# A change to a kernel

A Trainium2 kernel in Tile. Each change is traced through the code before it is run; then its result is given, and at the end why.

## The inputs

From the reference program:

~~~python
D_MODEL = 1024
BATCH = 1
SEQ = 1024
DEPTH = 1
DEC_BATCH = 8
DEC_SEQ = 4
PAST_LEN = 2048
PAGE_SIZE = 128
SSM_WIDTH = D_MODEL // 2
SSM_GROUP = 16
N_SSM_GROUPS = SSM_WIDTH // SSM_GROUP
SSM_STATE = 64
SSM_BLOCK = 128
HEAD_DIM = 64
ATTN_WIDTH = D_MODEL - SSM_WIDTH
N_HEADS = ATTN_WIDTH // HEAD_DIM
N_KV_HEADS = 2
GQA_GROUP = N_HEADS // N_KV_HEADS
Q_WIDTH = N_HEADS * HEAD_DIM
KV_WIDTH = N_KV_HEADS * HEAD_DIM
WINDOW = 128
ROPE_THETA = 500000.0
ROPE_DIM = HEAD_DIM // 4
N_MEM = 256
MEM_HEADS = 4
MEM_HEAD_DIM = D_MODEL // MEM_HEADS
D_FF = 2816
RMS_EPS = 1e-6
IN_WIDTH = SSM_WIDTH + Q_WIDTH + 2 * KV_WIDTH
NEG_INF = -1e30
kernel_name = "hymba_s5_swa_sink_macaron_memory_step"
_first_inputs = setup_inputs
_narrow_inputs = setup_inputs
~~~

The reference program's inputs, by name, type and shape:

~~~text
x_prompt: float32 [1, 1024, 1024]
x_sample: float32 [8, 4, 1024]
state_ssm_re: float32 [8, 32, 64]
state_ssm_im: float32 [8, 32, 64]
cache_swa_k: float32 [8, 128, 2, 64]
cache_swa_v: float32 [8, 128, 2, 64]
cache_mem_k: float32 [8, 256, 4, 256]
cache_mem_v: float32 [8, 256, 4, 256]
mem_prompt: float32 [1, 256, 1024]
ffn1_pre_g: float32 [1024]
ffn1_w_gate: float32 [1024, 2816]
ffn1_w_up: float32 [1024, 2816]
ffn1_w_down: float32 [2816, 1024]
ffn1_post_g: float32 [1024]
mix_pre_g: float32 [1024]
w_in: float32 [1024, 1280]
ssm_a_re: float32 [32, 64]
ssm_a_im: float32 [32, 64]
ssm_log_step: float32 [32]
ssm_b_re: float32 [32, 64, 16]
ssm_b_im: float32 [32, 64, 16]
ssm_c_re: float32 [32, 16, 64]
ssm_c_im: float32 [32, 16, 64]
ssm_d: float32 [512]
ssm_w_glu: float32 [512, 512]
ssm_b_glu: float32 [512]
attn_sinks: float32 [8]
ssm_out_g: float32 [512]
attn_out_g: float32 [512]
w_out: float32 [1024, 1024]
mix_post_g: float32 [1024]
mem_norm_g: float32 [1024]
w_mem_q: float32 [1024, 1024]
w_mem_k: float32 [1024, 1024]
w_mem_v: float32 [1024, 1024]
w_mem_o: float32 [1024, 1024]
xa_pre_g: float32 [1024]
xa_post_g: float32 [1024]
ffn2_pre_g: float32 [1024]
ffn2_w_gate: float32 [1024, 2816]
ffn2_w_up: float32 [1024, 2816]
ffn2_w_down: float32 [2816, 1024]
ffn2_post_g: float32 [1024]
~~~

## The kernel

This version passes the check below. Parts that the changes do not touch are left out, as marked.

~~~python
import math
import concourse.bass as bass
import concourse.tile as tile
from concourse import mybir
F32 = mybir.dt.float32
F32R = mybir.dt.float32r
I32 = mybir.dt.int32
AF = mybir.ActivationFunctionType
ALU = mybir.AluOpType
AX = mybir.AxisListType
PSUM = bass.MemoryType.PSUM
NT = 352
NP = 1024
NTOK = 1056
NH = 22
EPS = 1e-6
ORDER = (2, 0, 1)
P_ATT, P_SSM, P_U, P_GLU, P_MEM = 0, 10000, 20000, 25000, 30000
MAGIC = 12582912.0
PASSES = ((0, 0), (0, 1), (1, 0))
F_A = (0, 0, 1, 1)
G_FFN1_PRE, G_FFN1_POST, G_MIX_PRE, G_MIX_POST, G_XA_PRE, G_XA_POST, G_FFN2_PRE, G_FFN2_POST, G_MEM, G_CAT = range(10)
SP_W, SP_WS, SP_M, SP_C, SP_CS, SP_COS, SP_SIN, SP_N = 0, 64, 192, 320, 464, 592, 720, 848
def decoder_step(tc, a, o):
    nc = tc.nc
    v, sc, gp, pe, sy = nc.vector, nc.scalar, nc.gpsimd, nc.tensor, nc.sync
    def pool(name, side):
        return tc.alloc_tile_pool(name=name, bufs=1, side=side, reuse_waits="tile")
# ... lines 29 to 31 left out
    pbase = tc.alloc_tile_pool(name="pbase", bufs=1, space=PSUM)
    ps = [tc.alloc_tile_pool(name="psum", bufs=1, space=PSUM)]
# ... lines 34 to 36 left out
    def X(t, shape=(128, 8, NT), dtype=F32R):
        return xp[0].tile(list(shape), dtype, name=f"X{t}", tag=f"X{t}", bufs=2)
    def R(tag, shape, bufs=1, dtype=F32, p=None):
        return (p or rp[0]).tile(list(shape), dtype, name=tag, tag=tag, bufs=bufs)
    def K(i):
        return kp_.tile([128, 2816], F32, name=f"K{i}", tag=f"K{i}", bufs=1)
    def K8(i):
        return K(i).rearrange("p (k n) -> p k n", n=NT)
    def Q(n=NT):
        return sm.tile([128, NT], F32, name="q", tag="q", bufs=3)[:, :n]
    def S(n=NT):
        return sm.tile([128, NT], F32, name="sq", tag="sq", bufs=2)[:, :n]
    def tiny(w=8, tag="ti", bufs=12):
        return sm.tile([128, 8], F32, name=tag, tag=tag, bufs=bufs)[:, :w]
    turn = [ps[0]] * 6
    def bank():
        turn.append(turn.pop(0))
        return turn[-1].tile([128, 512], F32, name="mm", tag="mm", bufs=turn.count(turn[-1]))
    def pbank():
        return pbase.tile([128, 512], F32, name="px", tag="px", bufs=2)
    def wbank(tag, bufs=1):
        return ps[0].tile([128, 512], F32, name=tag, tag=tag, bufs=bufs)
    def at(base):
        tc.cur_priority = base
    def cload(p, name, shape):
        t = p.tile(shape, F32, name="c_" + name)
        sy.dma_start(t, a[name])
        return t
    def scratch(name, shape):
        return tc.dram_tile(shape, F32, name=name)
    def stage(src, raw=None, width=1024):
        if raw is None:
            raw = wp.tile([128, 1024], F32, name="raw", tag="raw", bufs=2)[:, :width]
        sy.dma_start(raw, src)
        return raw
    def loadw(src, raw=None, width=1024):
        if raw is None:
            raw = stage(src, width=width)
        w = wp.tile([128, 2, 1024], F32R, name="w", tag="w", bufs=6)[:, :, :width]
        sc.activation(w[:, 0], raw, AF.Copy)
        v.tensor_sub(w[:, 1], raw, w[:, 0].bitcast(F32))
        return w
    def mm3(p, w, col, x, k, first, last, n=NT):
        for i, (wa, xa) in enumerate(PASSES):
            pe.matmul(p, w[:, wa, col:col + 128], x[xa][:, k, :n],
                      start=first and i == 0, stop=last and i == 2)
    def total(n=NT):
        return sm.tile([128, NT], F32, name="tot", tag="tot", bufs=2)[:, :n]
    def addsq(tot, c, first, n=NT, eng=v):
        q = tot if first else S(n)
        sc.activation(q, c, AF.Square)
        if not first:
            eng.tensor_add(tot, tot, q)
    def sqsum(chunks, n=NT, eng=v):
        tot = total(n)
        for i, c in enumerate(chunks):
            addsq(tot, c, i == 0, n, eng)
        return tot
    def rsqrt(ms, y, t):
        v.tensor_scalar(y.bitcast(I32), ms.bitcast(I32), -0.5, float(0x5F1FFFF9), op0=ALU.mult, op1=ALU.add)
        v.scalar_tensor_tensor(t, y, -0.703952253, y, op0=ALU.mult, op1=ALU.mult)
        v.tensor_mul(t, t, ms)
        v.scalar_tensor_tensor(y, t, 0.703952253 * 2.38924456, y, op0=ALU.add, op1=ALU.mult)
        v.tensor_mul(t, y, y)
        v.tensor_mul(t, t, ms)
        v.tensor_scalar(ms, t, 0.375, -1.25, op0=ALU.mult, op1=ALU.add)
        v.tensor_mul(t, t, ms)
        v.scalar_tensor_tensor(y, t, 1.875, y, op0=ALU.add, op1=ALU.mult)
    def column(n):
        nb = -(-n // 128)
        w = -(-n // nb)
        return w, [min(m * w, n - w) for m in range(nb)]
    def spread_out(p, r, n):
        w, starts = column(n)
        for m, j in enumerate(starts):
            pe.matmul(p[:, 8 + j:8 + j + w], r[:w, m:m + 1].to_broadcast([w, 128]), ident[:w, :w],
                      start=True, stop=True)
        return p[:, 8:8 + n]
    def rstd(tot, n=NT, factor=1.0, tag="y", bufs=2, cols=None, p=None):
        w, starts = column(n)
        p = pbank() if p is None else p
        for m, j in enumerate(starts):
            pe.matmul(p[:w, m:m + 1], tot[:, j:j + w], ones[:, 0:1], start=True, stop=True)
        nb = len(starts)
        ms, r, t = tiny(nb), tiny(nb) if cols is None else cols, tiny(nb)
        v.tensor_scalar(ms[:w], p[:w, 0:nb], factor, EPS, op0=ALU.mult, op1=ALU.add)
        rsqrt(ms[:w], r[:w], t[:w])
        y = sm.tile([128, NT], F32, name=tag, tag=tag, bufs=bufs)[:, :n]
        sc.activation(y, spread_out(p, r, n), AF.Copy)
        return y
    def rstd_wide(tot, tag="y", bufs=2):
        p = pbank()[:, :NT]
        y = sm.tile([128, NT], F32, name=tag, tag=tag, bufs=bufs)
        pe.matmul(p, ones, tot, start=True, stop=True)
        v.tensor_scalar(tot, p, 1.0, EPS, op0=ALU.mult, op1=ALU.add)
        rsqrt(tot, y, S())
        return y
    def rstd_last(chunks):
        w, starts = column(NT)
        ps_ = [pbank(), pbank(), bank()]
        for k, c in enumerate(chunks):
            q = S()
            sc.activation(q, c, AF.Square)
            for p, j in zip(ps_, starts):
                pe.matmul(p[:w, 0:1], q[:, j:j + w], ones[:, 0:1], start=k == 0, stop=k == len(chunks) - 1)
        ms, r, t = tiny(3), tiny(3), tiny(3)
        for m, p in enumerate(ps_):
# ... lines 144 to 146 left out
    def split(x, hi, lo):
        sc.activation(hi, x, AF.Copy)
        v.tensor_sub(lo, x, hi.bitcast(F32))
    def gain(i, k):
        return gains[:, i * 8 + k:i * 8 + k + 1]
    def normed(x, gi, rs, hi, lo):
        t = Q()
        v.scalar_tensor_tensor(t, x, gi, rs, op0=ALU.mult, op1=ALU.mult)
        split(t, hi, lo)
    def half(hi, lo, h, gi, k):
        sc.activation(hi[:, k], h[:, k], AF.Copy, scale=gain(gi, k))
        v.scalar_tensor_tensor(lo[:, k], h[:, k], gain(gi, k), hi[:, k].bitcast(F32),
                               op0=ALU.mult, op1=ALU.subtract)
    def halves(t, h, gi):
        hi, lo = X(t), X(t)
        for k in range(8):
            half(hi, lo, h, gi, k)
        return hi, lo
    def pre_rstd(h, eng=v):
        return rstd(sqsum([h[:, k] for k in range(8)], eng=eng), tag="rs", bufs=3)
    def prenorm(t, h, gi, wide=False):
        hi, lo, tot = X(t), X(t), total()
        for k in range(8):
            half(hi, lo, h, gi, k)
            addsq(tot, h[:, k], k == 0)
        return hi, lo, (rstd_wide if wide else rstd)(tot, tag="rs", bufs=3)
    def postnorm(y, gi, resid, wide=False, last=False):
        ch = [y[:, k] for k in range(8)]
        rs = rstd_last(ch) if last else (rstd_wide if wide else rstd)(sqsum(ch))
        for k in range(8):
            v.scalar_tensor_tensor(y[:, k], y[:, k], gain(gi, k), rs, op0=ALU.mult, op1=ALU.mult)
            v.tensor_add(y[:, k], resid(k), y[:, k])
    def hidden(bufs):
        return R("hid", [128, 2, 2, NT], bufs, F32R)
    def gate_up(x, w, out):
        pg, pu = bank(), bank()
        for p, ww in ((pg, w[0]), (pu, w[1])):
            for k in range(8):
                mm3(p[:, :NT], ww, k * 128, x, k, k == 0, k == 7)
        s = R("sg", [128, NT], 2)
        v.tensor_mul(s, pg[:, :NT], x[2])
        sc.activation(s, s, AF.Silu)
        v.tensor_mul(s, s, pu[:, :NT])
        sc.dma_start(out, s)
    def down(wd, h, y, parts, rs=None, filler=lambda: None):
        for c0, n in parts:
            p = [bank() if c < 6 else pbank() for c in range(n)]
            for k in range(0, NH, 2):
# ... lines 195 to 200 left out
                else:
                    raw = wp.tile([128, 1024], F32, name="raw", tag="raw", bufs=2)
# ... lines 203 to 219 left out
    def slot(dtype=F32R):
        return xp[0].tile([128, 4, NT], dtype, name="xq", tag="xq", bufs=8)
# ... lines 222 to 224 left out
        def halves_of(name, x, to=None):
            hi, lo = to or (slot(), slot())
            sc.activation(hi, x, AF.Copy)
            v.tensor_sub(lo, x, hi.bitcast(F32))
            ops[name] = (hi, lo)
        def both(x):
            return x[:, 0:4], x[:, 4:8]
# ... lines 232 to 244 left out
    def pair_weights(src, j, raws, free):
# ... lines 246 to 250 left out
        def halves_of(name, x):
            if not free:
                w = wp.tile([128, 2, 2, 512], F32R, name="w", tag="w", bufs=6)
                free.extend((w[:, 0], w[:, 1]))
            w = ops[name] = free.pop(0)
            sc.activation(w[:, 0], x, AF.Copy)
            v.tensor_sub(w[:, 1], x, w[:, 0].bitcast(F32))
# ... lines 258 to 269 left out
    def pair_products(w, x, out, c21):
        def product(p, a_, b_, start):
            for k in range(4):
                for i, (wa, xa) in enumerate(PASSES):
                    pe.matmul(p, w[a_][:, wa, k * 128:k * 128 + 128], x[b_][xa][:, k],
                              start=start and k == 0 and i == 0, stop=k == 3 and i == 2, skip_group_check=True)
        pa, pb, pd = (bank()[:, :NT] for _ in range(3))
        p1, u, z = R("sg", [128, NT], 2), Q(), Q()
        product(pa, "a11", "b11", True)
        sc.activation(p1, pa, AF.Copy)
        yield
        product(pb, "a12", "b21", True)
        v.tensor_add(out[:, 0], p1, pb)
        product(pa, "s2", "t2", False)
        sc.activation(u, pa, AF.Copy)
        product(pd, "s1", "t1", True)
        product(pa, "s3", "t3", False)
        sc.activation(z, pa, AF.Copy)
# ... lines 288 to 294 left out
    def pair_gate_up(x, wg, wu, hs, home, filler=lambda: None):
        gs = K8(home).rearrange("p (i k) n -> p i k n", i=2)
        free, prev = [], None
        def raws(n):
            if n % 2:
                return [R("raw2", [128, 1024], 2) for _ in range(2)]
            return [wp.tile([128, 1024], F32, name="raw", tag="raw", bufs=2) for _ in range(2)]
        def finish(n, steps, h):
            next(steps)
            j, g = n // 2, gs[:, n // 2 % 2]
            if n % 2 == 0:
                sc.activation(g[:, 0:3], g[:, 0:3], AF.Silu)
            else:
                v.tensor_mul(h[:, 0:3], h[:, 0:3], g[:, 0:3])
                for i in range(2):
                    sc.dma_start(hs[i][:, 2 * j:2 * j + 2], h[:, 1:3] if i else h[:, 0::3])
            filler()
# ... lines 312 to 327 left out
    def norm_in_place(y, gi):
        rs = rstd_wide(sqsum([y[:, k] for k in range(8)]))
        for k in range(8):
            v.scalar_tensor_tensor(y[:, k], y[:, k], gain(gi, k), rs, op0=ALU.mult, op1=ALU.mult)
    def by_chunk(src):
        def get(k):
            x = total()
            sy.dma_start(x, src[:, k])
            return x
        return get
    gains = cload(const, "gains", [128, 88])
    r0 = wp.tile([128, 1024], F32, name="raw", tag="raw", bufs=2)
    def load_r0(i):
        sy.dma_start(r0[:, 512 * i:512 * i + 512], a["wg1"][0][:, 512 * i:512 * i + 512])
    def load_x(i, src, between=None):
        x = K8(i)
        for k in range(0, 8, 2):
            sy.dma_start(x[:, k:k + 2], src[:, k:k + 2])
            if between and k == 0:
                between()
        return x
    load_r0(0)
    raws = [r0]
    xr = {ORDER[0]: load_x(ORDER[0], a["xT"][ORDER[0]], lambda: load_r0(1))}
    k3 = K(3)
    raws += [stage(a["wu1"][0])] + [stage(a[n][1], k3[:, 1024 * i:1024 * i + 1024]) for i, n in enumerate(("wg1", "wu1"))]
    ident = cload(const, "ident", [128, 128])
    ones = const.tile([128, 128], F32, name="ones")
    v.memset(ones, 1.0 / 1024)
    rho = const.tile([128, 32], F32, name="rho")
# ... lines 358 to 365 left out
    def memory_kv(L):
        def half():
            return wp.tile([128, 2, 1024], F32R, name="w", tag="w", bufs=6).rearrange(
                "p a (b n) -> p (a b) n", n=256)
        hi, lo = half(), half()
        tot = sm.tile([128, NT], F32, name="tot", tag="tot", bufs=2)[:, :256]
        for f in range(2):
            raw = wp.tile([128, 1024], F32, name="raw", tag="raw", bufs=2).rearrange("p (k n) -> p k n", n=256)
            sy.dma_start(raw, a["memT"][:, 4 * f:4 * f + 4])
            for i in range(4):
                k = 4 * f + i
                sc.activation(hi[:, k], raw[:, i], AF.Copy, scale=gain(G_MEM, k))
                v.scalar_tensor_tensor(lo[:, k], raw[:, i], gain(G_MEM, k), hi[:, k].bitcast(F32),
                                       op0=ALU.mult, op1=ALU.subtract)
# ... lines 380 to 384 left out
        rc = const.tile([128, 2], F32, name="rc")
        rs = rstd(tot, 256, cols=rc)
        for c in range(8):
            w = loadw(a["w_mem_k"][c])
# ... lines 389 to 408 left out
    def ssm_prep():
        B = K(3)
        pos = [0]
        def take(n):
            r = B[:, pos[0]:pos[0] + n]
            pos[0] += n
            assert pos[0] <= 2816
            return r
        def tt(out, x, y, op=ALU.mult):
            v.tensor_tensor(out, x, y, op)
        def stt(out, x, s, y, op0, op1):
            v.scalar_tensor_tensor(out, x, s, y, op0=op0, op1=op1)
        def ts(out, x, s1, s2=None, op0=ALU.mult, op1=None):
            if s2 is None:
                v.tensor_scalar(out, x, s1, None, op0=op0)
            else:
                v.tensor_scalar(out, x, s1, s2, op0=op0, op1=op1)
        s1 = take(1)
        lre, lim = take(288), take(288)
        LR = lre.rearrange("p (g j) -> p g j", j=9)
        LI = lim.rearrange("p (g j) -> p g j", j=9)
        tbc, tbs = take(224), take(224)
        TBC = tbc.rearrange("p (k g) -> p k g", g=32)
        TBS = tbs.rearrange("p (k g) -> p k g", g=32)
# ... lines 433 to 449 left out
        def phase1():
# ... lines 451 to 475 left out
            S_ = [(-1) ** i / math.factorial(2 * i + 1) for i in range(8)][::-1]
            C_ = [(-1) ** i / math.factorial(2 * i) for i in range(9)][::-1]
# ... lines 478 to 540 left out
            R = s0[:, :256].rearrange("p (g b) -> p g b", b=8)
            Q = s0[:, 256:].rearrange("p (g b) -> p g b", b=8)
# ... lines 543 to 547 left out
        def double(T, tmp, k, gs, n):
            m = 1 << k
            bc, bs = (t[:, k, gs][:, None, :, None].to_broadcast([128, 2, n, m]) for t in (TBC, TBS))
            u = tmp[:, :2 * n * m].rearrange("p (z g m) -> p z g m", z=2, m=m)
            tt(T[:, :, :, m:2 * m], T[:, :, :, :m], bc)
            tt(u, T[:, :, :, :m], bs)
            tt(T[:, 0, :, m:2 * m], T[:, 0, :, m:2 * m], u[:, 1], ALU.subtract)
            tt(T[:, 1, :, m:2 * m], T[:, 1, :, m:2 * m], u[:, 0], ALU.add)
        def small_tables():
            pos[0] = base
            T = take(1024).rearrange("p (z g c) -> p z g c", z=2, c=16)
            tmp = take(512)
            v.memset(T[:, 0, :, 0], 1.0)
            v.memset(T[:, 1, :, 0], 0.0)
            for k in range(4):
                double(T, tmp, k, slice(0, 32), 32)
            for q in range(8):
                sc.dma_start(t16[q], T[:, :, 4 * q:4 * q + 4])
            sy.dma_start(t0[0], t16[0])
        def tables(q):
            pos[0] = base
            T = take(1024).rearrange("p (z g c) -> p z g c", z=2, c=128)
            tmp = take(512)
            if q < 7:
                sy.dma_start(t0[(q + 1) % 2], t16[q + 1])
            sc.activation(T[:, :, :, 0:16], t0[q % 2], AF.Copy)
            for k in range(4, 7):
                double(T, tmp, k, slice(4 * q, 4 * q + 4), 4)
            for i in range(4):
                sc.dma_start(spd[4 * q + i][:, SP_COS:SP_COS + 256].rearrange("p (z c) -> p z c", z=2), T[:, :, i])
        def groups(q):
# ... lines 579 to 582 left out
            bb, bb2, t64 = (take(64).rearrange("p (g h) -> p g h", h=16) for _ in range(3))
            gs = slice(4 * q, 4 * q + 4)
            cr = cre[:, gs][:, :, None].to_broadcast([128, 4, 16])
            ci = cim[:, gs][:, :, None].to_broadcast([128, 4, 16])
# ... lines 587 to 596 left out
            def j4(x, n):
                return x.rearrange("p g (j h) -> p g j h", h=16)[:, :, :n]
            for i in (0, 2):
                g = 4 * q + i
                def hb(x, n):
                    return x[:, i:i + 2][:, :, None, :].to_broadcast([128, 2, n, 16])
                def jb(x, n):
                    return x[:, g:g + 2, 0:n][:, :, :, None].to_broadcast([128, 2, n, 16])
# ... lines 605 to 609 left out
                tt(wt, wt, t2[:, :, 0:128], ALU.subtract)
                sc.activation(t2[0:64, :, 0:128], clx[0:64, :, 16:144], AF.Copy, scale=-1.0)
                sp = spp[g // 2]
                sc.dma_start(sp[:, :, SP_C:SP_C + 144], clx)
# ... lines 614 to 620 left out
                sc.activation(w8[:, :, 0:128], p3, AF.Copy)
                sc.activation(w8[:, :, 128:192], p3[:, :, 0:64], AF.Copy, scale=-1.0)
                sc.dma_start(sp[:, :, SP_W:SP_W + 192], w8)
                p = pbank()
                for n in range(2):
                    pe.matmul(p[:16, 128 * n:128 * n + 128], bb[:, i + n], clx[:, n, 0:128], start=True, stop=True)
                kp = sm.tile([128, 256], F32, name="kp", tag="tot", bufs=2)
                sc.activation(kp[:16], p[:16, 0:256], AF.Copy)
# ... lines 629 to 645 left out
    def post1(t, y, x=None):
        res = by_chunk(a["xT"][t]) if x is None else lambda k: x[:, k]
        postnorm(y, G_FFN1_POST, res)
        sc.dma_start(hd[0][t], y)
    def pre1(t, y):
        mid[t] = prenorm(t, y, G_MIX_PRE)
    def pre1_late(t, y, rs):
        mid[t] = halves(t, y, G_MIX_PRE) + (rs,)
    ta, tb, tc_ = ORDER
    h1 = [scratch(f"h1_{t}", [128, NH, NT]) for t in range(3)]
    w = wp.tile([128, 2, 1024], F32R, name="w", tag="w", bufs=6)
    for i in range(2):
        c = slice(512 * i, 512 * i + 512)
        sc.activation(w[:, 0, c], r0[:, c], AF.Copy)
        v.tensor_sub(w[:, 1, c], r0[:, c], w[:, 0, c].bitcast(F32))
    xa = halves(ta, xr[ta], G_FFN1_PRE)
    pre = [w] + [loadw(None, r) for r in raws[1:]]
    xa += (pre_rstd(xr[ta]),)
    prep = ssm_prep()
    def step(n=1):
        for _ in range(n):
            next(prep, None)
    for j in range(NH):
        ws = pre[2 * j:2 * j + 2] if j < 2 else (loadw(a["wg1"][j]), loadw(a["wu1"][j]))
        gate_up(xa, ws, h1[2][:, j])
        if j in (5, 9, 13, 17):
            step()
        if j == 3:
            for t in (tb, tc_):
                xr[t] = load_x(t, a["xT"][t])
                norm_in_place(xr[t], G_FFN1_PRE)
    y = K8(ta)
    down_steps = iter([1, 0] * 7)
    down(a["wd1"], h1[2], y, ((0, 8),), xa[2], lambda: step(next(down_steps, 0)))
    ops = pair_operands(xr[tb], xr[tc_], tc_, ta)
    seen, late = [], []
    def between():
        seen.append(1)
        if len(seen) == 12:
            post1(ta, y)
            late.append(pre_rstd(y))
        elif len(seen) > 0:
            step(2)
    pair_gate_up(ops, a["wg1"], a["wu1"], h1[:2], tb, between)
    xp[0].release()
    xp[0] = pool("x1b", "left")
    pre1_late(ta, y, late[0])
    for i, t in enumerate((tb, tc_)):
        y = K8((tc_, tb)[i])
        down(a["wd1"], h1[i], y, (((0, 8),), ((0, 4), (4, 4)))[i], filler=lambda: step(F_A[3]))
        if i:
            for _ in prep:
                pass
        marks[t] = tc.cur_priority
        post1(t, y, load_x((ta, 3)[i], a["xT"][t]))
        pre1(t, y)
    held = []
    def end():
        for p in (rp[0], kp_, xp[0], ps[0], *held, pbase, sm, wp, const):
            p.release()
    rp[0].release()
    mp = rp[0] = pool("m1", "right")
    vT = mp.tile([128, NTOK + 128], F32, name="vT")
    mask = cload(mp, "mask", [128, 256])
    sinks = cload(mp, "sinks", [128, 9])
    qT = mp.tile([128, 4, NTOK], F32, name="qT")
    k2, k0 = K(2), K(0)
    kz = k2[:, :2 * NTOK].rearrange("p (g n) -> p g n", g=2)
    k1 = K(1)
    rts = [k[:, 2 * NTOK:].rearrange("p (i n) -> p i n", i=2) for k in (k2, k1, k0)]
    uT = [k0[:, :2 * NTOK].rearrange("p (i n) -> p i n", i=2)]
    def proj(w, t, p=None):
        p = bank() if p is None else p
        for k in range(8):
            mm3(p[:, :NT], w, k * 128, mid[t], k, k == 0, k == 7)
        return p[:, :NT]
    after = tc.cur_priority
    at(marks[1] - 30)
    wq = [loadw(a["w_in"][c]) for c in range(4, 10)]
    gp.memset(kz[64:128, 0, :], 0.0)
    gp.memset(kz[0:64, 1, :], 0.0)
    swap = list(range(8, 16)) + list(range(8)) + list(range(16, 32))
    def rope(x, s, rt):
        v.stream_shuffle(s, x, swap)
        v.tensor_mul(s, s, rt[:, 1])
        v.tensor_mul(x, x, rt[:, 0])
    for t, rt in zip(ORDER, rts):
        cols = slice(t * NT, (t + 1) * NT)
        sy.dma_start(rt, a["rope"][t])
        p = [bank() for _ in wq]
        for k in range(8):
            for c in range(6):
                mm3(p[c][:, :NT], wq[c], k * 128, mid[t], k, k == 0, k == 7)
        for c in range(4):
            v.tensor_mul(qT[:, c, cols], p[c][:, :NT], mid[t][2])
        x, s = Q(), Q()
        v.tensor_mul(x, p[4][:, :NT], mid[t][2])
        v.tensor_mul(vT[:, cols], p[5][:, :NT], mid[t][2])
        rope(x, s, rt)
        v.tensor_add(kz[0:64, 0, cols], x[0:64], s[0:64])
        v.tensor_add(kz[64:128, 1, cols], x[64:128], s[64:128])
    tc.cur_priority = max(tc.cur_priority, after)
    for t, rt in zip(ORDER, rts):
        for c in range(4):
            x, s = qT[:, c, t * NT:(t + 1) * NT], Q()
            rope(x, s, rt)
            v.tensor_add(x, x, s)
    k3 = K(3)
    uT.append(k1[:, :2 * NTOK].rearrange("p (i n) -> p i n", i=2))
    pts = [k1[:, 2 * NTOK:2 * NTOK + 512], k3[:, 2048:2560]]
    sts = [k3[:, 1024 * i:1024 * i + 1024].rearrange("p (h s) -> p h s", h=4) for i in range(2)]
    fin = k3[:, 2560:2624].rearrange("p (q g) -> p q g", q=2)
    sc.dma_start(o["pk"][0:64], kz[0:64, 0, NP - 128:NTOK])
    sc.dma_start(o["pk"][64:128], kz[64:128, 1, NP - 128:NTOK])
    sc.dma_start(o["pv"], vT[:, NP - 128:NTOK])
    ps[0].release()
    ps[0] = tc.alloc_tile_pool(name="psw", bufs=1, space=PSUM)
    base = tc.cur_priority
    at(base + P_ATT)
    def softmax_tail(sct, nh, mx, sk, width):
        nm, den, es = (tiny(8, "ta", 16) for _ in range(3))
        v.tensor_scalar(nm[:, :nh], mx[:, :nh], -1.0, None, op0=ALU.mult)
        for h in range(nh):
            sc.activation(sct[:, h], sct[:, h], AF.Exp, bias=nm[:, h:h + 1], scale=1.0, accum_out=den[:, h:h + 1])
        v.tensor_add(es[:, :nh], sk, nm[:, :nh])
        sc.activation(es[:, :nh], es[:, :nh], AF.Exp)
        v.tensor_add(den[:, :nh], den[:, :nh], es[:, :nh])
        v.reciprocal(den[:, :nh], den[:, :nh])
        for h in range(nh):
            v.tensor_scalar(sct[:, h], sct[:, h], den[:, h:h + 1], None, op0=ALU.mult)
    for b in range(9):
        n = 128 if b < 8 else 32
        p = wbank("ac", 2)
        pe.transpose(p[:n, 0:128], vT[:, b * 128:b * 128 + n], ident)
        at_ = b * 128 if b < 8 else NTOK
        sc.activation(vT[:n, at_:at_ + 128], p[:n, 0:128], AF.Copy)
    def scores(b, half):
        k0, w = (b - 1) * 128, 256
        if b == 0:
            k0, w = 0, 128
        sts.append(sts.pop(0))
        st = sts[-1][:, :, :w]
        mx = tiny(4, "ta", 16)
        qs = slice(b * 128, b * 128 + 128)
        for i in range(2):
            c = 2 * half + i
            p = wbank("ac", 2)
            pp = p[:, :2 * w].rearrange("p (g s) -> p g s", g=2)
            pe.matmul(pp, qT[:, c, qs], kz[:, :, k0:k0 + w], start=True, stop=True)
            for g in range(2):
                h = 2 * c + g
                v.tensor_tensor_reduce(out=st[:, 2 * i + g], in0=pp[:, g], in1=mask[:, 256 - w:256], scale=0.125,
                                       scalar=sinks[:, h:h + 1], op0=ALU.add, op1=ALU.max,
                                       accum_out=mx[:, 2 * i + g:2 * i + g + 1])
        softmax_tail(st, 4, mx, sinks[:, 4 * half:4 * half + 4], w)
        return b, half, st, k0, w, qs
    def combine(b, half, st, k0, w, qs):
        po = wbank("po")
        nb = w // 128
        for kb in range(nb):
            p = wbank("ac", 2)
            for g in range(2):
                for i in range(2):
                    pe.transpose(p[:, g * 256 + i * 128:g * 256 + i * 128 + 128],
                                 st[:, 2 * i + g, kb * 128:kb * 128 + 128], ident)
            pts.append(pts.pop(0))
            pt = pts[-1]
            (sc.activation(pt, p, AF.Copy) if kb else v.tensor_copy(pt, p))
            blk = k0 // 128 + kb
            for g in range(2):
                pe.matmul(po[64 * g:64 * g + 64, :256], vT[:, blk * 128 + 64 * g:blk * 128 + 64 * g + 64],
                          pt[:, g * 256:g * 256 + 256], start=kb == 0, stop=kb == nb - 1, tile_position=(0, 64 * g))
        for i in range(2):
            sc.activation(qT[:, 2 * half + i, qs], po[:, 128 * i:128 * i + 128], AF.Copy)
    def attend(blocks):
        held = None
        for b in blocks:
            for half in range(2):
                now = scores(b, half)
                if held:
                    combine(*held)
                held = now
        combine(*held)
    attend((5, 6, 7))
    mark = tc.cur_priority
    at(base + P_U)
    wu = [loadw(a["w_in"][c]) for c in range(4)]
    for t in ORDER:
        for c in range(4):
            v.tensor_mul(uT[c // 2][:, c % 2, t * NT:(t + 1) * NT], proj(wu[c], t, pbank()), mid[t][2])
    xp[0].release()
    sp_ = xp[0] = pool("s1", "left")
    def L(tag, shape, bufs=1):
        return sp_.tile(list(shape), F32, name=tag, tag=tag, bufs=bufs)
    s0, s4 = L("s0", [128, 256]), L("s4", [128, 256])
    sy.dma_start(s0, a["s0"][:, 0:256])
    sy.dma_start(s4, rd)
    def ssm():
        s4g = s4.rearrange("p (g b) -> p g b", b=8)
        perm = cload(sp_, "perm", [128, 128])
        us = L("us", [128, 8, 8, 16])
        gp.memset(us[:8, :, 4:8, :], 0.0)
        U, YT, YS = {}, {}, {}
        def gather(j):
            u = uT[j // 2][:, j % 2]
            ut = L("ut", [128, 8, 8, 16])
            for q in range(2):
                p = wbank("su")
                for i in range(4):
                    tau = 7 - (4 * q + i)
                    pe.transpose(p[:, i * 128:i * 128 + 128], u[:, tau:NP:8], ident)
                sc.activation(ut[:, :, 4 * q:4 * q + 4, :].rearrange("p g i h -> p i g h"),
                              p.rearrange("p (i g h) -> p i g h", i=4, h=16), AF.Copy)
            ug = U[j] = L("ug", [128, 8, 136], 2)
            for q in range(2):
                p = wbank("su")
                for i in range(4):
                    pe.transpose(p[:, i * 128:i * 128 + 128],
                                 ut[:, 4 * q + i].rearrange("p i h -> p (i h)"), ident)
                sc.activation(ug[:, 4 * q:4 * q + 4, 0:128], p.rearrange("p (g c) -> p g c", g=4), AF.Copy)
            p = wbank("su")
            for t in range(4):
                pe.transpose(p[:8, (3 - t) * 128:(3 - t) * 128 + 128], u[:, NP + t:NTOK:4], ident)
            sc.activation(us[:8, :, 0:4, :].rearrange("p g i h -> p i g h"),
                          p[:8].rearrange("p (i g h) -> p i g h", i=4, h=16), AF.Copy)
            p = wbank("su")
            for g in range(8):
                pe.transpose(p[:, g * 8:g * 8 + 8], us[:8, g].rearrange("p i h -> p (i h)"), ident[:8, :8])
            v.tensor_copy(ug[:, :, 128:136], p[:, :64].rearrange("p (g b) -> p g b", b=8))
        def advance(j, pr):
            ug, g0 = U[j], 8 * j + 2 * pr
            sp = L("sp", [128, 2, SP_N], 3)
            sy.dma_start(sp, spp[g0 // 2])
            p = wbank("sab")
            A = p[:, 0:256].rearrange("p (i c) -> p i c", c=128)
            Bq = p[:, 256:512].rearrange("p (i c) -> p i c", c=128)
            x, y, z = (L(n, [128, 2, 128]) for n in ("zx", "zy", "z"))
            zz = [L(f"zz{i}", [128, 2, 129], 2) for i in range(2)]
            for i in range(2):
                u = ug[:, 2 * pr + i, 0:128]
                pe.matmul(A[:, i], sp[:, i, SP_W:SP_W + 128], u, start=True, stop=True)
                pe.matmul(Bq[:, i], sp[:, i, SP_WS:SP_WS + 128], u, start=True, stop=True)
            v.tensor_mul(x, A, sp[:, :, SP_COS:SP_COS + 128])
            v.tensor_mul(y, Bq, sp[:, :, SP_SIN:SP_SIN + 128])
# ... lines 890 to 897 left out
        def emit(j, pr, sp, zz):
            ug, g0 = U[j], 8 * j + 2 * pr
            if pr == 0:
                YT[j] = L("yt", [128, 8, 8, 16])
                YS[j] = L("ys", [8, 4, 8, 16])
            py = wbank("sy")
            for i in range(2):
                g = g0 + i
                ub = ug[:, 2 * pr + i, 128:136]
                pe.matmul(py[:, 384 + 8 * i:392 + 8 * i], sp[:, i, SP_W:SP_W + 128], ub, start=True, stop=True)
                ys = py[:8, 256 + 64 * i:320 + 64 * i]
                pe.matmul(ys, ub, sp[:, i, SP_M + 64:SP_M + 128], start=True, stop=False)
                pe.matmul(ys, s0[:, g * 8:g * 8 + 8], sp[:, i, SP_C + 16:SP_C + 80], start=False, stop=True)
                Y = py[:, i * 128:i * 128 + 128]
                pe.matmul(Y, ug[:, 2 * pr + i, 0:128], sp[:, i, SP_M:SP_M + 128], start=True, stop=False)
                pe.matmul(Y, zz[0][:, i, 0:128], sp[:, i, SP_C + 16:SP_C + 144], start=False, stop=False)
                pe.matmul(Y, zz[1][:, i, 0:128], sp[:, i, SP_CS:SP_CS + 128], start=False, stop=True)
            gs = slice(2 * pr, 2 * pr + 2)
            sc.activation(YT[j][:, :, gs, :].rearrange("p t g h -> p g t h"),
                          py[:, :256].rearrange("p (g t h) -> p g t h", g=2, h=16), AF.Copy)
# ... lines 918 to 922 left out
        def spread(j):
            u = uT[j // 2][:, j % 2]
            d = gains[:, 80 + j:81 + j]
            p = wbank("su")
            for t in range(4):
                pe.transpose(p[:, t * 8:t * 8 + 8], YS[j][:, t].rearrange("p k h -> p (k h)"), ident[:8, :8])
            uu = u[:, NP:NTOK].rearrange("p (b t) -> p t b", t=4)
            v.scalar_tensor_tensor(uu, uu, d, p[:, :32].rearrange("p (t b) -> p t b", t=4), op0=ALU.mult, op1=ALU.add)
            for q in range(2):
                p = wbank("su")
                for i in range(4):
                    pe.transpose(p[:, i * 128:i * 128 + 128],
                                 YT[j][:, 4 * q + i].rearrange("p g h -> p (g h)"), ident)
                uu = u[:, 0:NP].rearrange("p (c t) -> p t c", t=8)[:, 4 * q:4 * q + 4]
                v.scalar_tensor_tensor(uu, uu, d, p.rearrange("p (t c) -> p t c", t=4), op0=ALU.mult, op1=ALU.add)
        pairs = [(j, pr) for j in range(4) for pr in range(4)]
        gather(0)
        held = advance(0, 0)
        for n, (j, pr) in enumerate(pairs):
            if pr == 2 and j < 3:
                gather(j + 1)
            now = advance(*pairs[n + 1]) if n < 15 else None
            emit(*held)
            held = now
            if pr == 3:
                spread(j)
                if j == 1:
                    sc.activation(uT[0], uT[0], AF.Gelu_apprx_tanh)
        p = wbank("su")
        pe.matmul(p[:, :32], ident, fin[:, 0], start=True, stop=False)
        pe.matmul(p[:, :32], perm, fin[:, 1], start=False, stop=True)
        fo = L("z", [128, 32])
        v.tensor_copy(fo, p[:, :32])
        sc.dma_start(o["p_state"], fo)
        sc.dma_start(o["s_state"], s4)
    at(base + P_SSM)
    ssm()
    at(base + P_MEM)
    wgl = [loadw(a["w_glu"][i]) for i in range(2)]
    memory_kv(L)
    at(mark)
    kc, vc, smask = L("kc", [128, 8, 128]), L("vc", [128, 8, 128]), L("smask", [128, 2, 160])
    sy.dma_start(kc, a["swa_kT"])
    sy.dma_start(vc, a["swa_v"])
    sy.dma_start(smask, a["smask"])
    def swa_sample():
        qb = L("qb", [128, 8, 32])
        gp.memset(qb, 0.0)
        kn = L("kn", [128, 32])
        for g in range(2):
            r = slice(64 * g, 64 * g + 64)
            for c in range(4):
                gp.tensor_copy(qb[r, :, 16 * g + 4 * c:16 * g + 4 * c + 4],
                               qT[r, c, NP:NTOK].rearrange("p (b t) -> p b t", t=4))
            gp.tensor_copy(kn[r], kz[r, g, NP:NTOK])
        p = wbank("ac", 2)
        ps_ = p[:, :320].rearrange("p (f s) -> p f s", f=2)
        for b in range(8):
            r = slice(32 * (b % 4), 32 * (b % 4) + 32)
            pe.matmul(ps_[r, b // 4, 0:128], qb[:, b], kc[:, b], start=True, stop=True,
                      tile_position=(0, 32 * (b % 4)))
        for b in range(8):
            r = slice(32 * (b % 4), 32 * (b % 4) + 32)
            pe.matmul(ps_[r, b // 4, 128:160], qb[:, b], kn, start=True, stop=True,
                      tile_position=(0, 32 * (b % 4)))
        st, mx = L("sst", [128, 2, 160]), tiny(8, "ta", 16)
        for f in range(2):
            v.tensor_tensor_reduce(out=st[:, f], in0=ps_[:, f], in1=smask[:, f], scale=0.125,
                                   scalar=sinks[:, 8:9], op0=ALU.add, op1=ALU.max, accum_out=mx[:, f:f + 1])
        softmax_tail(st, 2, mx, sinks[:, 8:9].to_broadcast([128, 2]), 160)
        p1, p2 = wbank("ac", 2), wbank("po")
        for f in range(2):
            pe.transpose(p1[:, f * 128:f * 128 + 128], st[:, f, 0:128], ident)
            pe.transpose(p2[:32, f * 128:f * 128 + 128], st[:, f, 128:160], ident)
        t1, t2 = L("t1", [128, 256]), L("t2", [128, 256])
        v.tensor_copy(t1, p1[:, :256])
        v.tensor_copy(t2[:32], p2[:32, :256])
        p = wbank("ac", 2)
        for b in range(8):
            f, r4 = b // 4, 32 * (b % 4)
            r = slice(r4, r4 + 32)
            pe.matmul(p[r, f * 128:f * 128 + 128], t1[:, f * 128 + r4:f * 128 + r4 + 32], vc[:, b],
                      start=True, stop=False, tile_position=(0, r4))
            pe.matmul(p[r, f * 128:f * 128 + 128], t2[:32, f * 128 + r4:f * 128 + r4 + 32], vT[:32, NTOK:NTOK + 128],
                      start=False, stop=True, tile_position=(0, r4))
        ot = L("t1", [128, 256])
        v.tensor_copy(ot, p[:, :256])
        p = wbank("ac", 2)
        for f in range(2):
            pe.transpose(p[:, f * 128:f * 128 + 128], ot[:, f * 128:f * 128 + 128], ident)
        for f in range(2):
            for g in range(2):
                r = slice(64 * g, 64 * g + 64)
                for c in range(4):
                    v.tensor_copy(
                        qT[r, c, NP + 16 * f:NP + 16 * f + 16].rearrange("p (b t) -> p b t", t=4),
                        p[r, f * 128:f * 128 + 128].rearrange("p (b e c t) -> p b e c t", b=4, e=2, c=4)[:, :, g, c])
    arms = {}
    def arm(t):
        arms[t] = rstd(sqsum([qT[:, c, t * NT:(t + 1) * NT] for c in range(4)]), factor=2.0, tag="rs", bufs=3,
                       p=wbank("ac", 2))
    swa_sample()
    arm(2)
    attend((0, 1, 2))
    arm(0)
    attend((3, 4))
    arm(1)
# ... lines 1030 to 1033 left out
    ps[0] = tc.alloc_tile_pool(name="psum2", bufs=1, space=PSUM)
    pmm = ps[0]
    held.append(pmm)
    ps[0] = tc.alloc_tile_pool(name="psg", bufs=1, space=PSUM)
    turn[:] = [pmm] * 2 + [ps[0]] * 4
# ... lines 1039 to 1041 left out
    def cat(t, f):
        cols = slice(t * NT, (t + 1) * NT)
        return [qT[:, c, cols] for c in range(4)] if f else [uT[j // 2][:, j % 2, cols] for j in range(4)]
    def cat_norm(t, f, rs):
        for n, x in enumerate(cat(t, f)):
            k = 4 * f + n
            q = Q()
            v.scalar_tensor_tensor(q, x, gain(G_CAT, k), rs, op0=ALU.mult, op1=ALU.mult)
            split(q, mixed[t][0][:, k], mixed[t][1][:, k])
# ... lines 1051 to 1088 left out
    def project(src, xs, order, done, before=lambda t: None, filler=lambda: None, ks=range(8)):
        res = [loadw(src[c]) for c in range(4)]
        for t in order:
            before(t)
            y = K8(ys.pop(0))
            for c in range(8):
                w = res[c] if c < 4 else loadw(src[c])
                p = bank()
                for k in ks:
                    mm3(p[:, :NT], w, k * 128, xs[t], k, k == ks[0], k == ks[-1])
                if len(xs[t]) == 3:
                    v.tensor_mul(y[:, c], p[:, :NT], xs[t][2])
                else:
# ... lines 1102 to 1104 left out
    def resid(src):
        def get(k):
            x = Q()
            sy.dma_start(x, src[:, k])
            return x
        return get
    xa, cx, xn = {}, {}, {}
    def after_out(t, y):
        postnorm(y, G_MIX_POST, resid(hd[0][t]), True)
        sc.dma_start(hd[1][t], y)
        xa[t] = prenorm(t, y, G_XA_PRE, True)
    k1 = K(1)
    mk = k1[:, :2048].rearrange("p (k m) -> p k m", k=8)
# ... lines 1118 to 1122 left out
    ps[0] = tc.alloc_tile_pool(name="psx", bufs=1, space=PSUM)
    turn[:] = [pmm] * 2
    k0 = K(0)
    mv = k0[:, :2048].rearrange("p (m n) -> p m n", m=2)
    sy.dma_start(mv, o["pmv"])
    def mem_prompt(t, qx):
        hi, lo = cx[t]
        n = NT if t < 2 else NP - 2 * NT
        for hp in range(2):
            for c0 in range(0, n, 128):
                bs = min(128, n - c0)
                p = wbank("cs", 2)
                for i in range(2):
                    for d in range(2):
# ... lines 1137 to 1139 left out
                nm, den = tiny(2, "ta", 16), tiny(2, "ta", 16)
                v.tensor_reduce(nm[:bs], p[:bs].rearrange("p (i m) -> p i m", i=2), AX.X, ALU.max, negate=True)
                v.tensor_scalar(nm[:bs], nm[:bs], 1.0 / 16, None, op0=ALU.mult)
                e = R("P", [128, 2, 256], 2)
                for i in range(2):
                    sc.activation(e[:bs, i], p[:bs, i * 256:i * 256 + 256], AF.Exp, bias=nm[:bs, i:i + 1],
                                  scale=1.0 / 16, accum_out=den[:bs, i:i + 1])
                v.reciprocal(den[:bs], den[:bs])
                for i in range(2):
# ... lines 1149 to 1151 left out
                for m in range(2):
                    for i in range(2):
                        pe.transpose(p4[:, m, i, :bs], e[:bs, i, m * 128:m * 128 + 128], ident[:bs, :bs])
                pts.append(pts.pop(0))
                pt = pts[-1]
                v.tensor_copy(pt[:, :, :, :bs], p4[:, :, :, :bs])
                p = wbank("cv").rearrange("p (k q) -> p k q", k=4)
                for i in range(2):
                    for d in range(2):
                        k = 2 * (2 * hp + i) + d
                        for m in range(2):
                            pe.matmul(p[:, 2 * i + d, :bs], mv[:, m, k * 128:k * 128 + 128], pt[:, m, i, :bs],
                                      start=m == 0, stop=m == 1)
                ks, cs = slice(4 * hp, 4 * hp + 4), slice(c0, c0 + bs)
                sc.activation(hi[:, ks, cs], p[:, :, :bs], AF.Copy)
                v.tensor_sub(lo[:, ks, cs], p[:, :, :bs], hi[:, ks, cs].bitcast(F32))
    def mem_sample(qx):
        hi, lo = cx[2]
        c0 = NP - 2 * NT
        def spread(src):
            z = R("qz", [128, 1056], 2)
            gp.memset(z, 0.0)
            for h in range(4):
                v.tensor_copy(z[:, h * 256:h * 256 + 288].rearrange("p (b x) -> p b x", x=36)[:, :, 0:4],
                              src[:, h].rearrange("p (b t) -> p b t", t=4))
            return z[:, 0:1024].rearrange("p (h b c) -> p h b c", h=4, c=32)
        def sweep(p, src, z):
            for d in range(2):
                for b in range(8):
                    m = R("kv", [128, 4, 256], 2)
                    sy.dma_start(m, src[b, d])
                    for h in range(4):
                        pe.matmul(p[32 * h:32 * h + 32, 0:256], z[d][:, h, b], m[:, h],
                                  start=d == 0 and b == 0, stop=d == 1 and b == 7, tile_position=(0, 32 * h))
                    yield
        z = [spread(qx[:, d::2, c0:NT]) for d in range(2)]
        yield
        p = wbank("sw")
        yield from sweep(p, a["mem_kT"], z)
        p = p[:, 0:256]
        nm, den = tiny(1, "tq", 2), tiny(1, "tq", 2)
        v.tensor_reduce(nm, p, AX.X, ALU.max, negate=True)
        v.tensor_scalar(nm, nm, 1.0 / 16, None, op0=ALU.mult)
        e = Q(256).rearrange("p (m k) -> p m k", m=2)
        sc.activation(e.rearrange("p m k -> p (m k)"), p, AF.Exp, bias=nm, scale=1.0 / 16, accum_out=den)
        v.reciprocal(den, den)
        v.tensor_scalar(e, e, den, None, op0=ALU.mult)
        p = wbank("sw")
        for m in range(2):
            pe.transpose(p[:, m * 128:m * 128 + 128], e[:, m], ident)
        z = [spread(p[:, m * 128:m * 128 + 128].rearrange("p (h c) -> p h c", h=4)) for m in range(2)]
        p = wbank("sw")
        yield from sweep(p, a["mem_v"], z)
        e = Q(256).rearrange("p (m k) -> p m k", m=2)
        v.tensor_copy(e.rearrange("p m k -> p (m k)"), p[:, 0:256])
        p = wbank("sw")
        for d in range(2):
            pe.transpose(p[:, d * 128:d * 128 + 128], e[:, d], ident)
# ... lines 1210 to 1214 left out
    def step():
        for g in sample:
            next(g, None)
    def after_q(t, y):
        cx[t] = (X(t), X(t))
        if t == 2:
            sample.append(mem_sample(y))
            step()
        mem_prompt(t, y)
    project(a["w_mem_q"], xa, ORDER, after_q, filler=step)
    def drain(t):
        while t == 2 and next(sample[0], 0) is None:
            pass
    def last_norm(t, y):
        postnorm(y, G_XA_POST, resid(hd[1][t]), True)
        sc.dma_start(hd[2][t], y)
        if t == 0:
            xn[t] = prenorm(t, y, G_FFN2_PRE, True)
            return
        norm_in_place(y, G_FFN2_PRE)
        xn[t] = y
    rest = []
    def after_o(t, y):
        if t == 0:
            last_norm(t, y)
        else:
            rest.append((t, y))
    project(a["w_mem_o"], cx, (0, 1, 2), after_o, drain, step)
    ps[0].release()
    ps[0] = tc.alloc_tile_pool(name="psf", bufs=1, space=PSUM)
# ... lines 1245 to 1247 left out
    def finish2(t, y, home=None):
        if home is None:
            res = by_chunk(hd[2][t])
        else:
            x = load_x(home, hd[2][t])
            res = lambda k: x[:, k]
        postnorm(y, G_FFN2_POST, res, last=t == 2)
        for k in range(0, 8, 2):
            sc.dma_start(o["yT"][t, :, k:k + 2], y[:, k:k + 2])
# ... lines 1257 to 1273 left out
def _layout(i):
# ... lines 1275 to 1277 left out
    def wl(w, m=128):
        k, n = w.shape
        return c(w.reshape(k // 128, 128, n // m, m).transpose(2, 1, 0, 3).reshape(n // m, 128, k // 128 * m))
    def vec(x):
        return x.reshape(-1, 128).T
# ... lines 1283 to 1302 left out
    def rows2(re, im):
        return np.concatenate([re, im], 0)
# ... lines 1305 to 1319 left out
    pos = np.concatenate([np.arange(1024), np.tile(2048 + np.arange(4), 8)]).astype(f)
    inv = f(500000.0) ** (-np.arange(8, dtype=f) * f(2.0 / 16))
    ang = pos[None, :] * inv[:, None]
    rope = np.zeros((2, 128, NTOK), f)
    rope[0] = 1.0
    for r in (0, 64):
# ... lines 1326 to 1329 left out
    ok = np.where(s < 128, s >= q, s - 128 <= q)
    d["mask"] = np.where(ok, 0.0, -1e30).astype(f)
    r = np.arange(128)
    b4, t = r // 32, r % 4
# ... lines 1334 to 1350 left out
_OUTS = {"yT": (3, 128, 8, NT), "p_state": (128, 32), "s_state": (128, 256), "pk": (128, 160), "pv": (128, 160),
         "pmk": (128, 8, 256), "pmv": (128, 2, 1024), "skc": (8, 124, 128), "svc": (8, 124, 128)}
def _unlay(r):
    import numpy as np
    c = np.ascontiguousarray
    y = r["yT"].transpose(0, 3, 2, 1).reshape(NTOK, 1024)
    ps = r["p_state"].reshape(2, 64, 32).transpose(0, 2, 1)
    ss = r["s_state"].reshape(2, 64, 32, 8).transpose(0, 3, 2, 1)
    def new(n):
        return r[n][:, 128:].T.reshape(8, 4, 2, 64)
    return (c(y[:1024].reshape(1, 1024, 1024)), c(y[1024:].reshape(8, 4, 1024)),
            c(ps[0][None]), c(ps[1][None]),
            c(r["pk"][:, :128].T.reshape(1, 128, 2, 64)), c(r["pv"][:, :128].T.reshape(1, 128, 2, 64)),
            c(r["pmk"].transpose(2, 1, 0).reshape(1, 256, 4, 256)),
            c(r["pmv"].transpose(1, 0, 2).reshape(1, 256, 4, 256)),
            c(ss[0]), c(ss[1]),
            np.concatenate([r["skc"].reshape(8, 124, 2, 64), new("pk")], 1),
            np.concatenate([r["svc"].reshape(8, 124, 2, 64), new("pv")], 1))
def kernel(**inputs):
    import numpy as np
    import concourse.bacc as bacc
    from concourse.bass_utils import run_bass_kernel_spmd
    arrays = _layout({n: np.asarray(x) for n, x in inputs.items()})
    nc = bacc.Bacc("TRN2", target_bir_lowering=False, num_devices=1)
    a = {n: nc.dram_tensor(n, x.shape, F32, kind="ExternalInput").ap() for n, x in arrays.items()}
    o = {n: nc.dram_tensor("o_" + n, s, F32, kind="ExternalOutput").ap() for n, s in _OUTS.items()}
    with tile.TileContext(nc, schedule_with_timeline_sim=True) as tc:
        decoder_step(tc, a, o)
    r = run_bass_kernel_spmd(nc, [{n: x for n, x in arrays.items()}], core_ids=[0]).results[0]
    return _unlay({n: r["o_" + n] for n in _OUTS})
~~~

## The check

Each version is built for the chip and then run in the instruction-level simulator with its race detector on. The run must end, and the outputs must be finite and agree with the reference within bounds. A version can fail by a data race, a semaphore race, a deadlock, NaN or inf, wrong values, a read of memory that it has not written, or a refusal by the build. The simulator fills memory that was never written with NaN and refuses most reads of bytes that still belong to an earlier tile. Tile gives a tile its slot at its first write; tiles of one tag take their slots in the order in which the code first writes them, while other ready work may be reordered; a deadlock over slots is found when the kernel is built.

## Change 1, to the kernel above

~~~diff
--- before.py
+++ after.py
@@ -710,7 +710,7 @@
     sinks = cload(mp, "sinks", [128, 9])
     qT = mp.tile([128, 4, NTOK], F32, name="qT")
     k2, k0 = K(2), K(0)
-    kz = k2[:, :2 * NTOK].rearrange("p (g n) -> p g n", g=2)
+    kT = k2[:, :NTOK]
     k1 = K(1)
     rts = [k[:, 2 * NTOK:].rearrange("p (i n) -> p i n", i=2) for k in (k2, k1, k0)]
     uT = [k0[:, :2 * NTOK].rearrange("p (i n) -> p i n", i=2)]
@@ -722,8 +722,6 @@
     after = tc.cur_priority
     at(marks[1] - 30)
     wq = [loadw(a["w_in"][c]) for c in range(4, 10)]
-    gp.memset(kz[64:128, 0, :], 0.0)
-    gp.memset(kz[0:64, 1, :], 0.0)
     swap = list(range(8, 16)) + list(range(8)) + list(range(16, 32))
     def rope(x, s, rt):
         v.stream_shuffle(s, x, swap)
@@ -742,8 +740,7 @@
         v.tensor_mul(x, p[4][:, :NT], mid[t][2])
         v.tensor_mul(vT[:, cols], p[5][:, :NT], mid[t][2])
         rope(x, s, rt)
-        v.tensor_add(kz[0:64, 0, cols], x[0:64], s[0:64])
-        v.tensor_add(kz[64:128, 1, cols], x[64:128], s[64:128])
+        v.tensor_add(kT[:, cols], x, s)
     tc.cur_priority = max(tc.cur_priority, after)
     for t, rt in zip(ORDER, rts):
         for c in range(4):
@@ -753,10 +750,10 @@
     k3 = K(3)
     uT.append(k1[:, :2 * NTOK].rearrange("p (i n) -> p i n", i=2))
     pts = [k1[:, 2 * NTOK:2 * NTOK + 512], k3[:, 2048:2560]]
-    sts = [k3[:, 1024 * i:1024 * i + 1024].rearrange("p (h s) -> p h s", h=4) for i in range(2)]
+    sts = [x.rearrange("p (h s) -> p h s", h=4)
+           for x in (k3[:, 0:1024], k3[:, 1024:2048], k2[:, NTOK:NTOK + 1024])]
     fin = k3[:, 2560:2624].rearrange("p (q g) -> p q g", q=2)
-    sc.dma_start(o["pk"][0:64], kz[0:64, 0, NP - 128:NTOK])
-    sc.dma_start(o["pk"][64:128], kz[64:128, 1, NP - 128:NTOK])
+    sc.dma_start(o["pk"], kT[:, NP - 128:NTOK])
     sc.dma_start(o["pv"], vT[:, NP - 128:NTOK])
     ps[0].release()
     ps[0] = tc.alloc_tile_pool(name="psw", bufs=1, space=PSUM)
@@ -787,14 +784,18 @@
         st = sts[-1][:, :, :w]
         mx = tiny(4, "ta", 16)
         qs = slice(b * 128, b * 128 + 128)
+        pp = [wbank("ac", 2).rearrange("p (i s) -> p i s", i=2)[:, :, :w] for _ in range(2)]
         for i in range(2):
             c = 2 * half + i
-            p = wbank("ac", 2)
-            pp = p[:, :2 * w].rearrange("p (g s) -> p g s", g=2)
-            pe.matmul(pp, qT[:, c, qs], kz[:, :, k0:k0 + w], start=True, stop=True)
+            for g in range(2):
+                r = slice(64 * g, 64 * g + 64)
+                pe.matmul(pp[g][:, i], qT[r, c, qs], kT[r, k0:k0 + w], start=True, stop=True,
+                          tile_position=(64 * g, 0))
+        for i in range(2):
+            c = 2 * half + i
             for g in range(2):
                 h = 2 * c + g
-                v.tensor_tensor_reduce(out=st[:, 2 * i + g], in0=pp[:, g], in1=mask[:, 256 - w:256], scale=0.125,
+                v.tensor_tensor_reduce(out=st[:, 2 * i + g], in0=pp[g][:, i], in1=mask[:, 256 - w:256], scale=0.125,
                                        scalar=sinks[:, h:h + 1], op0=ALU.add, op1=ALU.max,
                                        accum_out=mx[:, 2 * i + g:2 * i + g + 1])
         softmax_tail(st, 4, mx, sinks[:, 4 * half:4 * half + 4], w)
@@ -818,14 +819,14 @@
         for i in range(2):
             sc.activation(qT[:, 2 * half + i, qs], po[:, 128 * i:128 * i + 128], AF.Copy)
     def attend(blocks):
-        held = None
+        held = []
         for b in blocks:
             for half in range(2):
-                now = scores(b, half)
-                if held:
-                    combine(*held)
-                held = now
-        combine(*held)
+                held.append(scores(b, half))
+                if len(held) == 3:
+                    combine(*held.pop(0))
+        for x in held:
+            combine(*x)
     attend((5, 6, 7))
     mark = tc.cur_priority
     at(base + P_U)
@@ -974,7 +975,7 @@
             for c in range(4):
                 gp.tensor_copy(qb[r, :, 16 * g + 4 * c:16 * g + 4 * c + 4],
                                qT[r, c, NP:NTOK].rearrange("p (b t) -> p b t", t=4))
-            gp.tensor_copy(kn[r], kz[r, g, NP:NTOK])
+            gp.tensor_copy(kn[r], kT[r, NP:NTOK])
         p = wbank("ac", 2)
         ps_ = p[:, :320].rearrange("p (f s) -> p f s", f=2)
         for b in range(8):
~~~

### Trace

1. The hunks, in order.
- H1: `kz` [128, 2, 1056] becomes `kT = k2[:, :NTOK]`, columns 0..1055 of tile K2.
- H2: two GpSimd memsets of `kz` removed.
- H3: one `v.tensor_add(kT[:, cols], x, s)` on 128 partitions replaces two half adds.
- H4: `sts` gains a third buffer, `k2[:, 1056:2080]`; one DMA writes `o["pk"]`.
- H5: `scores` takes two "ac" PSUM tiles (bufs=2) up front; four K=64 matmuls with `tile_position=(64 * g, 0)`; the reduces read `pp[g][:, i]`.
- H6: `attend` holds up to three score results before `combine`.
- H7: `kn[r]` is copied from `kT[r, NP:NTOK]`.

2. Do the views of `k2` overlap? K2 has 2816 columns. `kT` is 0..1055, the new score buffer 1056..2079, and `rts[0] = k2[:, 2 * NTOK:]` is 2112..2815 (704 = 2 × 352). They are disjoint and in range, and 1024 = 4 × 256 fits `h=4`. No tile or tag is added, so SBUF use is unchanged.

3. Who writes `kT` before it is read, with the memsets gone? ORDER is (2, 0, 1), so `cols` is 704..1055, 0..351, 352..703. All 1056 columns are written on all 128 partitions from `x` and `s`, both fully written by `v.tensor_mul(x, p[4][:, :NT], ...)` and `rope`. Both inputs start at partition 0. The memsets filled only the halves `kz[64:128, 0]` and `kz[0:64, 1]`, which no longer exist. The new score buffer is written by the reduce `out=st[:, 2 * i + g]` over columns `:w` before the Exp and the transposes read the same `:w`.

4. Which waits went with the memsets? They were writers of `k2` and carried its wait for the K2 slot (bufs=1). The first write of `k2` is now `sy.dma_start(rt, a["rope"][t])` at t = 2, into `rts[0]`. The slot is given at that write, after the earlier K2 tile is released. Later K2 requests are in left-out lines or come through `ys`, which is not printed. `k2` already lived until the last `scores` read of `kz` in `attend((3, 4))`. It now lives at most until the last `combine` of that same call, which also reads K3 or K1 buffers held before. The GpSimd neighbours are `gp.memset(us...)` and `gp.memset(qb, 0.0)`, which used nothing from the removed pair.

5. H4 and H7, values. `kT[:, 896:1056]` is [128, 160], the shape of `"pk": (128, 160)`. Rows 0..63 equal the old `kz[0:64, 0]`, rows 64..127 the old `kz[64:128, 1]`. The same identity makes `kn[r]` unchanged for g = 0 and 1.

6. Do the new matmuls compute the old scores? Old: `pp[:, g]` = `qT[:, c, qs]`ᵀ · `kz[:, g]` over 128 rows, 64 of them zero. New: `qT[r, c, qs]` [64, 128] against `kT[r, k0:k0 + w]` [64, w], the non-zero rows only. For b = 5: k0 = 512, w = 256, keys 512..767, output columns 0..255 for i = 0 and 256..511 for i = 1. For b = 0: k0 = 0, w = 128, columns 0..127 and 256..383. For b = 7: keys 768..1023. The reduce pairs `pp[g][:, i]` with `st[:, 2 * i + g]` and h = 2c + g as before, so the numbers agree.

7. Are the operands legal? The Trainium skill, "TensorE: Matmul & The Clock Gate", states that the tile's row must match the start partition of both SBUF operands and its column the start partition of the output. For g = 1 both `qT[64:128]` and `kT[64:128]` start at 64, and the output starts at 0: (64, 0) matches. For g = 0 it is (0, 0). Each output is at most 256 fp32 columns, inside one bank.

8. Do two row tiles write one bank? The Trainium skill, "PSUM — Partial Sum Buffer", warns that TensorE writes from different row tiles of one tiling mode into one bank × quadrant collide. Issue order is (i0,g0)→`pp[0]`, (i0,g1)→`pp[1]`, (i1,g0)→`pp[0]`, (i1,g1)→`pp[1]`. `pp[0]` gets only row tile 0 and `pp[1]` only row tile 64, and the two are live together, hence in different banks. Across calls the banks may swap. The new tile's first matmul then waits for the release of the slot's earlier tile, which follows that tile's VectorE or ScalarE readers, themselves after its TensorE writes. No row-tile pair meets unordered in a bank.

9. Does the second `start=True` in a bank spoil the first result? That same page states such a matmul clears the written-bits of the bank, not the data. The i = 0 group is complete (`start=True, stop=True`) and nothing accumulates on it. The reduce reads intact data.

10. Can the "ac" tag deadlock? `scores` now holds both slots. All four matmuls precede the four reduces in code, and those reduces need only `mask`, `sinks`, `st` and an `mx` slot. `combine` takes one "ac" tile per kb and frees it at the copy into `pt`. `arm` takes one through `p=wbank("ac", 2)` between `attend` calls, and `swa_sample` never holds more than two. No tile is held across a `scores` call, so both slots come free. PSUM bank count is unchanged.

11. Rotation of `sts`, calling the buffers A, B, C (C in `k2`). `attend((5, 6, 7))` runs s1→A, s2→B, s3→C, combine 1, s4→A, combine 2, s5→B, combine 3, s6→C, combine 4, then combines 5 and 6. Each buffer is read by its combine before the next write in code order: s4 overwrites A after combine 1. `attend((0, 1, 2))` repeats A, B, C twice. `attend((3, 4))` runs A, B, C, combine 1, A, combine 2, then 3 and 4. Three buffers match the threshold `len(held) == 3`, and every call drains its list.

12. Do delayed combines disturb `qT`? `combine(b, half)` writes `qT[:, 2 * half + i, qs]`, and only `scores(b, half)` reads that block as queries, earlier in code. `arm(2)` reads columns 704..1055, which lie in blocks 5..7 and the sample columns, all combined. `arm(0)` reads 0..351 after blocks 0..2, and `arm(1)` reads 352..703 after blocks 2..5.

13. Tag "ta" (bufs=16): each `scores` takes `mx`, `nm`, `den`, `es`, all last read inside `softmax_tail`; the returned tuple holds none. A deeper `held` adds no live tiny tile. The other users are in `mem_prompt`, partly left out.

14. Weighing. Steps 2 to 6 find all reads written and values equal, steps 10 to 13 find no slot cycle and no overwritten buffer. The riskiest new access is the pair of row-tiled matmuls into PSUM. It is closed by `pp = [wbank("ac", 2)... for _ in range(2)]` with the write `pp[g][:, i]`, one bank per row tile. The residual risk is a refusal by the build of the 64-row tile form, or a race report on bank reuse. The version is expected to pass.

Verdict before the run: it passes the check (chance of passing: 82 in 100).

### Result

The version passed the check. It also gave the right result on a Trainium2 chip.

## Why change 1 passed

A near version failed with a data race:

~~~text
PsumBankConflict: PSUM bank conflict (core 0): PE WRITE(ac_8591) and the earlier PE WRITE(ac_8591) both use PSUM bank 3, partitions 0-31, and nothing orders them: the earlier instruction is PE instruction #5064 and engine PE is only synchronized with PE instructions through #5062. PSUM collision: two Tensor Engine matmuls from different row tiles (stationary operands at SBUF partitions 0 and 64, tiling mode 64x128) write the same PSUM bank quadrant (partitions 0-127 and 0-127) without ordering. The PE array runs different row tiles of one tiling mode concurrently; on trn2 this is NRT error 1004 (PSUM_COLLISION) at 4 or more fp32 columns per matmul and silently wrong sums at 1-2 columns.
[cut]
~~~

From that version to this one:

~~~diff
--- before.py
+++ after.py
@@ -785,14 +785,16 @@
         mx = tiny(4, "ta", 16)
         qs = slice(b * 128, b * 128 + 128)
+        pp = [wbank("ac", 2).rearrange("p (i s) -> p i s", i=2)[:, :, :w] for _ in range(2)]
         for i in range(2):
             c = 2 * half + i
-            p = wbank("ac", 2)
-            pp = p[:, :2 * w].rearrange("p (g s) -> p g s", g=2)
             for g in range(2):
                 r = slice(64 * g, 64 * g + 64)
-                pe.matmul(pp[:, g], qT[r, c, qs], kT[r, k0:k0 + w], start=True, stop=True, tile_position=(64 * g, 0))
+                pe.matmul(pp[g][:, i], qT[r, c, qs], kT[r, k0:k0 + w], start=True, stop=True,
+                          tile_position=(64 * g, 0))
+        for i in range(2):
+            c = 2 * half + i
             for g in range(2):
                 h = 2 * c + g
-                v.tensor_tensor_reduce(out=st[:, 2 * i + g], in0=pp[:, g], in1=mask[:, 256 - w:256], scale=0.125,
+                v.tensor_tensor_reduce(out=st[:, 2 * i + g], in0=pp[g][:, i], in1=mask[:, 256 - w:256], scale=0.125,
                                        scalar=sinks[:, h:h + 1], op0=ALU.add, op1=ALU.max,
                                        accum_out=mx[:, 2 * i + g:2 * i + g + 1])
~~~

The place most likely to break is the new score matmul in `scores`. With the zero-padded `kz` gone, each head pair runs as two 64-row matmuls, at `tile_position=(64 * g, 0)`, both writing output partitions 0..127. The deciding rule is in the Trainium skill, "PSUM — Partial Sum Buffer": TensorE writes from different row tiles of one tiling mode must not meet in one bank × quadrant without ordering. The message states the same rule.

The line that keeps it right is `pp = [wbank("ac", 2).rearrange(...)[:, :, :w] for _ in range(2)]`, with the write `pp[g][:, i]`. Indexing the tile by `g` gives row tile 0 one bank and row tile 64 the other; the two tiles are live together, so they hold the two slots of the tag.

The near version took one `p = wbank("ac", 2)` per `i` and wrote `pp[:, g]`, so both row tiles went into one tile. The message shows that: both writes name `ac_8591`, bank 3, stationary operands at partitions 0 and 64, mode 64x128, and #5064 lies beyond the synchronised #5062. Disjoint columns did not protect them. The original kernel could write both groups into one bank because one 128-row matmul over `kz` did it.

The trace in hindsight. Step 8 decided it: it traced the four matmuls to `pp[0]` and `pp[1]` by row tile and named the collision that the near version met. One statement is false, without harm: step 13 places the other users of tag "ta" in `mem_prompt`, but `swa_sample` also takes its `mx` by `tiny(8, "ta", 16)` and three more tiles in its `softmax_tail` call, all last read inside that call. Step 4 rested partly on left-out lines, the later requests for K2. The result settles both doubts of step 14: the build accepted the 64-row tile form, and no race was reported on reuse of the "ac" banks across calls. It also settles the slot questions of steps 4 and 10, since the build found no deadlock. The run on the chip gave the right result.

To carry over. When a change splits a 128-row matmul into row tiles with `tile_position=(64 * g, 0)`, check that each row tile writes its own PSUM tile; separate columns of one bank do not keep them apart.
